# Earlier staging of the output-projection weights across the end of the attention loop and the sample-attention phase

A Trainium2 kernel in raw Bass, reviewed for correctness before it was run.

## The reference

~~~python
import math
import jax, jax.numpy as jnp
from jax import lax
import numpy as np
D_MODEL = 1024
BATCH = 1
SEQ = 2048
DEPTH = 1
DEC_BATCH = 1
DEC_SEQ = 32
PAST_LEN = 512
CHUNK = 64
MIX_WIDTH = D_MODEL
POOL_WIDTH = MIX_WIDTH // 2
POOL_WINDOWS = (2, 4, 8, 16)
POOL_GROUPS = len(POOL_WINDOWS)
POOL_GROUP_WIDTH = POOL_WIDTH // POOL_GROUPS
POOL_HIST = max(POOL_WINDOWS) - 1
SB_WIDTH = MIX_WIDTH - POOL_WIDTH
SB_HEAD_DIM = 64
SB_HEADS = SB_WIDTH // SB_HEAD_DIM
SB_SCALE = 1.0 / math.sqrt(SB_HEAD_DIM)
QBLOCK = 128
D_FF = int(math.ceil(8 * D_MODEL / 3 / 256)) * 256
DEEPNORM_ALPHA = (2 * DEPTH) ** 0.25
DEEPNORM_BETA = (8 * DEPTH) ** -0.25
LN_EPS = 1e-5
kernel_name = "pool_stickbreak_hybrid_stream_step"
def layer_norm(x, gain=None, bias=None):
    xf = x.astype(jnp.float32)
    mu = jnp.mean(xf, axis=-1, keepdims=True)
    xc = xf - mu
    var = jnp.mean(xc * xc, axis=-1, keepdims=True)
    y = xc * lax.rsqrt(var + LN_EPS)
    if gain is not None:
        y = y * gain.astype(jnp.float32) + bias.astype(jnp.float32)
    return y
def multiscale_pool(u_ext, n_hist, w_pool_l, scale_l):
    b, l, c = u_ext.shape
    t = l - n_hist
    uf = u_ext.astype(jnp.float32)
    cs = jnp.concatenate([jnp.zeros((b, 1, c), jnp.float32), jnp.cumsum(uf, axis=1)], axis=1)
    end = n_hist + 1 + jnp.arange(t)
    cs_end = cs[:, n_hist + 1:]
    cur = uf[:, n_hist:]
    groups = []
    for g, w in enumerate(POOL_WINDOWS):
        sl = slice(g * POOL_GROUP_WIDTH, (g + 1) * POOL_GROUP_WIDTH)
        start = jnp.maximum(end - w, 0)
        count = (end - start).astype(jnp.float32)[None, :, None]
        win_sum = cs_end[..., sl] - jnp.take(cs[..., sl], start, axis=1)
        groups.append(win_sum / count - cur[..., sl])
    pooled = jnp.stack(groups, axis=2)
    mixed = jnp.einsum("btgc,gcd->btgd", pooled, w_pool_l.astype(jnp.float32)).reshape(b, t, c)
    return mixed * scale_l.astype(jnp.float32)
def stick_breaking_block(q_blk, q_pos, k, v, k_pos):
    z = jnp.einsum("bqhd,bkhd->bhqk", q_blk.astype(jnp.float32), k.astype(jnp.float32)) * SB_SCALE
    mask = k_pos[None, :] < q_pos[:, None]
    log_1mb = jnp.where(mask, jax.nn.log_sigmoid(-z), 0.0)
    log_a = jax.nn.log_sigmoid(z) + lax.cumsum(log_1mb, axis=3, reverse=True) - log_1mb
    a = jnp.where(mask, jnp.exp(log_a), 0.0)
    return jnp.einsum("bhqk,bkhd->bqhd", a, v.astype(jnp.float32))
def stick_breaking_prompt(q, k, v):
    b, s, h, d = q.shape
    nb = s // QBLOCK
    qb = q.reshape(b, nb, QBLOCK, h, d).transpose(1, 0, 2, 3, 4)
    k_pos = jnp.arange(s)
    def one_block(args):
        blk, i = args
        q_pos = i * QBLOCK + jnp.arange(QBLOCK)
        return stick_breaking_block(blk, q_pos, k, v, k_pos)
    out = lax.map(one_block, (qb, jnp.arange(nb)))
    return out.transpose(1, 0, 2, 3, 4).reshape(b, s, h, d)
def stick_breaking_sample(q, k_all, v_all, n_past):
    t = q.shape[1]
    k_pos = jnp.arange(k_all.shape[1])
    q_pos = n_past + jnp.arange(t)
    return stick_breaking_block(q, q_pos, k_all, v_all, k_pos)
def token_mixers(h, w_in_l, w_pool_l, pool_scale_l, hist):
    b, t, _ = h.shape
    proj = h @ w_in_l
    u = proj[..., :POOL_WIDTH]
    o = POOL_WIDTH
    q = proj[..., o:o + SB_WIDTH].reshape(b, t, SB_HEADS, SB_HEAD_DIM)
    k = proj[..., o + SB_WIDTH:o + 2 * SB_WIDTH].reshape(b, t, SB_HEADS, SB_HEAD_DIM)
    v = proj[..., o + 2 * SB_WIDTH:o + 3 * SB_WIDTH].reshape(b, t, SB_HEADS, SB_HEAD_DIM)
    if hist is None:
        u_ext, n_hist = u, 0
        sb = stick_breaking_prompt(q, k, v)
    else:
        cache_k_l, cache_v_l, pool_l = hist
        u_ext, n_hist = jnp.concatenate([pool_l, u], axis=1), POOL_HIST
        sb = stick_breaking_sample(q, jnp.concatenate([cache_k_l, k], axis=1),
                                   jnp.concatenate([cache_v_l, v], axis=1), cache_k_l.shape[1])
    pool_out = multiscale_pool(u_ext, n_hist, w_pool_l, pool_scale_l)
    mixed = jnp.concatenate([pool_out, sb.reshape(b, t, SB_WIDTH)], axis=-1).astype(h.dtype)
    return mixed, k, v, u_ext[:, -POOL_HIST:]
def run_trunk(x, c, hist, w_ada, b_ada, w_in, w_pool, pool_scale, w_o,
              ln1_g, ln1_b, w_gu, w_down, ln2_g, ln2_b):
    dt = x.dtype
    ks, vs, ps = [], [], []
    cond = jax.nn.silu(c)
    for l in range(DEPTH):
        mod = (cond @ w_ada[l] + b_ada[l]).astype(jnp.float32)[:, None, :]
        sh1, sc1, g1, sh2, sc2, g2 = jnp.split(mod, 6, axis=-1)
        h = (layer_norm(x) * (1.0 + sc1) + sh1).astype(dt)
        layer_hist = None if hist is None else (hist[0][l], hist[1][l], hist[2][l])
        mixed, k, v, pool_state = token_mixers(h, w_in[l], w_pool[l], pool_scale[l], layer_hist)
        mix_out = (mixed @ w_o[l]).astype(jnp.float32)
        x = layer_norm(DEEPNORM_ALPHA * x.astype(jnp.float32) + g1 * mix_out, ln1_g[l], ln1_b[l]).astype(dt)
        h = (layer_norm(x) * (1.0 + sc2) + sh2).astype(dt)
        gu = h @ w_gu[l]
        ff = ((jax.nn.silu(gu[..., :D_FF]) * gu[..., D_FF:]) @ w_down[l]).astype(jnp.float32)
        x = layer_norm(DEEPNORM_ALPHA * x.astype(jnp.float32) + g2 * ff, ln2_g[l], ln2_b[l]).astype(dt)
        ks.append(k)
        vs.append(v)
        ps.append(pool_state)
    return x, jnp.stack(ks), jnp.stack(vs), jnp.stack(ps)
def setup_inputs(seed: int = 0) -> dict:
    key = jax.random.key(seed)
    kk = jax.random.split(key, 20)
    f32 = jnp.float32
    nrm = lambda k, shape: jax.random.normal(k, shape, f32)
    v_col = jnp.concatenate([jnp.ones((POOL_WIDTH + 2 * SB_WIDTH,), f32),
                             jnp.full((SB_WIDTH,), DEEPNORM_BETA, f32)])
    return {
        "x_prompt": nrm(kk[0], (BATCH, SEQ, D_MODEL)),
        "x_sample": nrm(kk[1], (DEC_BATCH, DEC_SEQ, D_MODEL)),
        "cache_k": nrm(kk[2], (DEPTH, DEC_BATCH, PAST_LEN, SB_HEADS, SB_HEAD_DIM)),
        "cache_v": DEEPNORM_BETA * nrm(kk[3], (DEPTH, DEC_BATCH, PAST_LEN, SB_HEADS, SB_HEAD_DIM)),
        "state_pool": nrm(kk[4], (DEPTH, DEC_BATCH, POOL_HIST, POOL_WIDTH)),
        "c_prompt": nrm(kk[5], (BATCH, D_MODEL)),
        "c_sample": nrm(kk[6], (DEC_BATCH, D_MODEL)),
        "w_ada": 0.5 * D_MODEL ** -0.5 * nrm(kk[7], (DEPTH, D_MODEL, 6 * D_MODEL)),
        "b_ada": 0.02 * nrm(kk[8], (DEPTH, 6 * D_MODEL)),
        "w_in": D_MODEL ** -0.5 * nrm(kk[9], (DEPTH, D_MODEL, POOL_WIDTH + 3 * SB_WIDTH)) * v_col,
        "w_pool": POOL_GROUP_WIDTH ** -0.5 * nrm(kk[10], (DEPTH, POOL_GROUPS, POOL_GROUP_WIDTH, POOL_GROUP_WIDTH)),
        "pool_scale": 1.0 + 0.1 * nrm(kk[11], (DEPTH, POOL_WIDTH)),
        "w_o": DEEPNORM_BETA * MIX_WIDTH ** -0.5 * nrm(kk[12], (DEPTH, MIX_WIDTH, D_MODEL)),
        "ln1_g": 1.0 + 0.02 * nrm(kk[13], (DEPTH, D_MODEL)),
        "ln1_b": 0.02 * nrm(kk[14], (DEPTH, D_MODEL)),
        "w_gu": D_MODEL ** -0.5 * nrm(kk[15], (DEPTH, D_MODEL, 2 * D_FF)),
        "w_down": DEEPNORM_BETA * D_FF ** -0.5 * nrm(kk[16], (DEPTH, D_FF, D_MODEL)),
        "ln2_g": 1.0 + 0.02 * nrm(kk[17], (DEPTH, D_MODEL)),
        "ln2_b": 0.02 * nrm(kk[18], (DEPTH, D_MODEL)),
    }
def reference(x_prompt, x_sample, cache_k, cache_v, state_pool, c_prompt, c_sample,
              w_ada, b_ada, w_in, w_pool, pool_scale, w_o, ln1_g, ln1_b,
              w_gu, w_down, ln2_g, ln2_b):
    y_prompt, new_k_prompt, new_v_prompt, new_pool_prompt = run_trunk(
        x_prompt, c_prompt, None, w_ada, b_ada, w_in, w_pool, pool_scale, w_o,
        ln1_g, ln1_b, w_gu, w_down, ln2_g, ln2_b)
    y_sample, new_k_sample, new_v_sample, new_pool_sample = run_trunk(
        x_sample, c_sample, (cache_k, cache_v, state_pool), w_ada, b_ada, w_in, w_pool, pool_scale, w_o,
        ln1_g, ln1_b, w_gu, w_down, ln2_g, ln2_b)
    return (y_prompt, y_sample, new_k_prompt, new_v_prompt, new_pool_prompt,
            new_k_sample, new_v_sample, new_pool_sample)
_drawn_inputs = setup_inputs
def setup_inputs(seed=0):
    import zlib
    import numpy as np
    out = dict(_drawn_inputs(seed))
    spreads = {}
    factors = {'cache_k': 8.0,
     'cache_v': 7.297,
     'state_pool': 4.718,
     'pool_scale': 5.304,
     'ln1_g': 20.531,
     'ln1_b': 21.55,
     'ln2_g': 23.292,
     'ln2_b': 23.719,
     'w_gu': 3.612,
     'w_down': 3.615}
    for name, (base, spread) in spreads.items():
        noise = np.random.default_rng([zlib.crc32(name.encode()), seed]).standard_normal(out[name].shape)
        drawn = base * np.exp(spread * noise) if base else spread * noise
        out[name] = __import__('jax').numpy.asarray(drawn.astype(out[name].dtype))
    for name, factor in factors.items():
        out[name] = (out[name] * factor).astype(out[name].dtype)
    return out
~~~

## The kernel before

This version passed the check below.

Parts that the change does not touch are left out, as marked.

~~~python
import concourse.bass as bass
from concourse import mybir
from contextlib import ExitStack
f32 = mybir.dt.float32
f16 = mybir.dt.float16
bf16 = mybir.dt.bfloat16
i32 = mybir.dt.int32
ALU = mybir.AluOpType
ACT = mybir.ActivationFunctionType
AX = mybir.AxisListType
RMAX = bass.bass_isa.ReduceOp.max
P = 128
D = 1024
KD = D // P
SEQ = 2048
NT = SEQ // P
TS = 32
TOK = SEQ + TS
PAST = 512
HIST = 15
PW = 512
SBW = 512
HD = 64
NH = SBW // HD
NPAIR = NH // 2
FF = 2816
NF = FF // P
BLK = 512
ALPHA = 2.0 ** 0.25
EPS = 1e-5
SCALE = HD ** -0.5
TOP = 14
FAR = -1.0e30
HW = P * KD * 2
SBCOLS = 1056
LN_ROOT = 32.0
def encoder_step(nc, x_prompt, x_sample, cache_k, cache_v, state_pool, c_prompt, c_sample,
                 w_ada, b_ada, w_in, w_pool, pool_scale, w_o, ln1_g, ln1_b,
                 w_gu, w_down, ln2_g, ln2_b,
                 y_prompt, y_sample, new_k_prompt, new_v_prompt, new_pool_prompt,
                 new_k_sample, new_v_sample, new_pool_sample):
    ctx = ExitStack()
    with ctx:
        def sb(name, shape, dt):
            return ctx.enter_context(nc.sbuf_tensor(name, shape, dt))
        def sem(name):
            return ctx.enter_context(nc.semaphore(name))
        q_s_dram = nc.dram_tensor("q_s_dram", (NPAIR, P, TS), f32).ap()
        k_s_dram = nc.dram_tensor("k_s_dram", (NPAIR, P, TS), f32).ap()
        q_hl_dram = nc.dram_tensor("q_hl_dram", (NPAIR, 2, P, SEQ), f16).ap()
        k_hl_dram = nc.dram_tensor("k_hl_dram", (NPAIR, 2, P, SEQ), f16).ap()
        pool_dram = nc.dram_tensor("pool_dram", (4, P, TOK), f32).ap()
        x1_dram = nc.dram_tensor("x1_dram", (TOK, D), f32).ap()
# ... lines 54 to 61 left out
        WORK = 33000
        work = sb("work", [P, WORK], f32)
        ps = ctx.enter_context(nc.psum_tensor("ps", [P, 8, 512], f32))
# ... lines 65 to 71 left out
        C_SGU, C_SWD, C_SWO, C_SMIX = 5, 6, 7, 8
        C_FGU, C_FWD, C_FWO, C_FMIX, C_SHID, C_FHID = 9, 10, 11, 12, 13, 14
        C_F1, C_F2, C_FWOMIX, C_FDOWN = 15, 16, 17, 18
        C_W = 20
        C_EPS = 19
        C_PSCALE = 24
        C_BOUND = 28
        C_POOLMAX = 36
        C_VMAX = 40
        C_TS, C_TF = 64, 72
        C_ZNOW = 61
        C_SPARE = 63
        C_Z = 80
        C_INV = 46
        def c1(i, n=1):
            return col[:, i:i + n]
        A_X = [w32(0, 1024), w32(1024, 1024)]
        A_XH = [w32(2048, 1024), w32(3072, 1024)]
        A_HF = [w32(4096, 1024), w32(5120, 1024)]
        A_WADA = w32(6144, 16384).rearrange("p (s k n) -> p s k n", s=4, k=KD)
        A_BROW = w32(22528, 128)
        A_MROW = w32(22656, 2048)
        A_CROW = w32(26624, 128)
        CT = small[:, 96:112].rearrange("p (b k) -> p b k", b=2)
        A_CSIG = w32(26768, 16)
        A_HISTROW = w32(26784, 512)
        A_STAT = [w32(27296, 16), w32(27312, 16)]
        A_RS = [w32(27328, 4), w32(27332, 4)]
        B_RAW = [w32(6144, 1024), w32(7168, 1024)]
        B_HL = [w16(8192, 2048), w16(9216, 2048)]
        UW = 2112
        B_U = w32(10240, UW)
        B_S = [w32(12352, UW), w32(14464, UW)]
        B_THL = [w16(23360 + 2048 * s, 4096).rearrange("p (h t) -> p h t", h=2) for s in range(2)]
        B_VT = [w32(12352, TOK), w32(14464, TOK)]
        B_STG = [w32(16576, 512), w32(17088, 512)]
        B_WPOOL = w32(17600, 512)
        B_NPOOL = w32(18112, 1024)
        B_QT = [w32(19200, TOK), w32(21280, TOK)]
        B_CV = w32(28700, 2048)
        HIST_T = w32(30748, 60)
        C_Q = [w16(1024 * e, 2048) for e in range(2)]
        C_K = [w16(at, 4096).rearrange("p (h t) -> p h t", h=2) for at in (2048, 24384)]
        C_VHL = w16(4096, 4096).rearrange("p (e i c) -> p e i c", e=2, i=NT)
        PB = 516
        C_PR = w32(6144, 8 * PB)
        C_A = w32(10272, 4096).rearrange("p (s j n) -> p s j n", s=2, j=4)
        C_AT = [w16(14368 + 512 * i, 1024).rearrange("p (h n) -> p h n", h=2) for i in range(4)]
        C_ST = [w32(16416, 512), w32(16928, 512)]
        C_PIECE = [w32(17440, TOK), w32(30810, 2048)]
        C_CK = w32(19520, 2048).rearrange("p (i c) -> p i c", c=512)
        C_CKT = w32(21568, 2048).rearrange("p (h t) -> p h t", h=4)
        C_VRAW = [w32(21568 + D * e, D).rearrange("p (i c) -> p i c", c=HD) for e in range(2)]
        C_QS = w32(23616, 128).rearrange("p (h t) -> p h t", h=4)
        C_KS = w32(23744, 128).rearrange("p (h t) -> p h t", h=4)
        C_VN = w32(23872, 512)
        C_SP = [w32(24384, 548), w32(24932, 548)]
        C_SA = [w32(25480, 544), w32(26024, 544)]
        C_SAT = [w32(26568, 640), w32(27208, 640)]
        C_SST = w32(27848, 128)
        C_OLOW = w32(26568, 512)
        MOD_ROW = w32(27976, 256)
        D_WO = w16(0, 16384).rearrange("p (h k n) -> p h k n", h=2, k=KD)
        D_X = [w32(8192, 1024), w32(9216, 1024)]
        D_R = [w32(10240, 1024), w32(11264, 1024)]
        D_X1 = [w32(12288, 1024), w32(13312, 1024)]
        D_XH = [w32(14336, 1024), w32(15360, 1024)]
        D_RAW = D_X1 + D_XH
        D_HF = [w32(16384, 1024), w32(17408, 1024)]
        D_G1 = w32(18432, 2048).rearrange("p (b n) -> p b n", b=2)
        D_LN1 = w32(20480, 2048).rearrange("p (b n) -> p b n", b=2)
        D_STAT = [w32(22528, 16), w32(22544, 16)]
        D_ONES = w32(22560, P)
        D_REP = w32(16384, 2048).rearrange("p (b k m) -> p b k m", b=2, k=KD)
        E_HID = w16(0, NF * 2 * SBCOLS).rearrange("p (j h t) -> p j h t", j=NF, h=2)
        E0 = NF * SBCOLS
        E_GRAW = w32(E0, 2048).rearrange("p (k w n) -> p k w n", k=KD, w=2)
        E_GHL = [w16(E0 + 2048 + 3072 * s, 4096).rearrange("p (h k w n) -> p h k w n", h=2, k=KD, w=2)
                 for s in range(2)]
        E_DRAW = w32(E0, 1408).rearrange("p (j n) -> p j n", n=P)
        E_DHL = [w16(E0 + 1408 + 2816 * s, 5632).rearrange("p (h j n) -> p h j n", h=2, j=NF)
                 for s in range(2)]
        E1 = E0 + 7168
        E_SIG = w32(E1, 512)
        E_T = w32(E1 + 512, 512)
        E_H = w32(E1 + 1024, 512)
        E_X1 = [w32(E1 + 1536, 1024), w32(E1, 1024)]
        E_STAT = [w32(32980, 16), w32(E1 + 1024, 16)]
# ... lines 160 to 183 left out
        cv_in = sem("cv_in")
        fin_max, fin_ar, fin_set = sem("fin_max"), sem("fin_ar"), sem("fin_set")
        out_small = sem("out_small")
        head_in = [sem("head_in0"), sem("head_in1")]
# ... lines 188 to 192 left out
        z_mm, sg_set, be_set, scan_set, prod_set = (sem("z_mm"), sem("sg_set"), sem("be_set"),
                                                    sem("scan_set"), sem("prod_set"))
        at_mm, at_act, at_dve, av_mm = sem("at_mm"), sem("at_act"), sem("at_dve"), sem("av_mm")
        o_scaled, o_split = sem("o_scaled"), sem("o_split")
        smp_in = sem("smp_in")
        ck_mm, ck_set, sz_mm, ssig, sprod, sat_mm, sat_set, so_mm, so_split = (
            sem("ck_mm"), sem("ck_set"), sem("sz_mm"), sem("ssig"), sem("sprod"), sem("sat_mm"),
            sem("sat_set"), sem("so_mm"), sem("so_split"))
        g1_rep, g1_mm, g1_set = sem("g1_rep"), sem("g1_mm"), sem("g1_set")
        wo_raw = [sem(f"wo_raw{s}") for s in range(4)]
        wo_hi, wo_lo = sem("wo_hi"), sem("wo_lo")
        dx_in = [sem("dx_in0"), sem("dx_in1")]
        ln1_in = sem("ln1_in")
        d_mm, d_mo, d_res, d_aggr1, d_rstd1 = sem("d_mm"), sem("d_mo"), sem("d_res"), sem("d_aggr1"), sem("d_rstd1")
        d_x1, d_aggr2, d_rstd2, d_xhat = sem("d_x1"), sem("d_aggr2"), sem("d_rstd2"), sem("d_xhat")
# ... lines 208 to 233 left out
        BLKS = [(0, BLK), (1, BLK), (2, BLK), (3, BLK), (4, TS)]
# ... lines 235 to 240 left out
        TERMS = [(0, 0), (0, 1), (1, 0)]
        PRW = C_PR.rearrange("p (j s n) -> p j s n", j=4, s=2)
        UNITS = [(b, kc) for b in range(4) for kc in range(b, -1, -1)]
        NU = len(UNITS)
        PASSES = [(0, (0, 1), (0, 1), 0), (1, (0, 2), (0, 4), 16), (1, (1,), (1, 2), 32)]
# ... lines 246 to 258 left out
        PIECES = "agmggmggggmgdddmdo"
        NPIECE = len(PIECES)
        PIECE_N = {"g": 1408, "d": 1408, "o": 2048}
        flat_of = {kind: w[0].rearrange("a b -> (a b)").rearrange("(p n) -> p n", p=P)
                   for kind, w in (("g", w_gu), ("d", w_down), ("o", w_o))}
        MAX_OF = [i for i, kind in enumerate(PIECES) if kind in "gdo"]
        NEW_MAX, ALL_MAX = small[:, 16:16 + len(MAX_OF)], small[:, 66:66 + len(MAX_OF)]
# ... lines 266 to 270 left out
        def _(sp):
# ... lines 272 to 292 left out
            sp.dma_start(A_HISTROW[0:HIST, :], state_pool[0, 0]).then_inc(hist_in, 16)
            sp.dma_start(ln2_rows[:, 0, :], ln2_g[0:1, :].partition_broadcast(P)).then_inc(misc_in, 16)
            sp.dma_start(ln2_rows[:, 1, :], ln2_b[0:1, :].partition_broadcast(P)).then_inc(misc_in, 16)
            sp.dma_start(col[:, C_PSCALE:C_PSCALE + 4],
                         pool_scale[0].rearrange("(g p) -> p g", p=P),
# ... lines 298 to 381 left out
                if kind == "a":
                    ins = sp.dma_start(C_PIECE[0], pool_dram[hp])
                elif kind == "m":
                    ins = sp.dma_start(C_PIECE[s][:, 0:2048].rearrange("p (k n) -> p k n", k=KD),
                                       w_ada_k[:, :, bass.ds(hp * D + 2 * D + 256 * place(i), 256)])
                else:
                    n = PIECE_N[kind]
                    ins = sp.dma_start(C_PIECE[s][:, 0:n],
                                       flat_of[kind][:, bass.ds(hp * (PIECES.count(kind) * n) + place(i) * n, n)])
                ins.then_inc(piece_in[s], 16)
            sp.wait_ge(pool_stored, 64)
            sp.dma_start(C_CK, cache_k[0, 0].rearrange("(i p) h d -> p i (h d)", p=P)).then_inc(smp_in, 16)
            sp.dma_start(C_QS, q_s_dram.rearrange("h p t -> p h t")).then_inc(smp_in, 16)
            sp.dma_start(C_KS, k_s_dram.rearrange("h p t -> p h t")).then_inc(smp_in, 16)
            sp.dma_start(C_VN[0:TS, :], nv_s).then_inc(smp_in, 16)
            def load_head(hp, e):
                sp.wait_ge(av_mm, (hp - 1) * (8 * NU) + 4 * NU * (e + 1))
                sp.wait_ge(v_lo, 2 * (hp - 1) + e + 1)
                load_qk(hp, e)
                load_v(hp, e)
            def load_pair(hp, behind, ahead):
                for i in range(NPIECE):
                    load_piece(hp, i)
                    if i == 3 and behind:
                        load_head(hp, 1)
                    if i == 13 and ahead:
                        load_head(hp + 1, 0)
            load_pair(0, False, True)
            with sp.Fori(1, NPAIR - 1) as hp:
                load_pair(hp, True, True)
            load_pair(NPAIR - 1, True, False)
            sp.wait_ge(so_split, 1)
            w_o_k = w_o[0].rearrange("(k p) n -> k p n", p=P)
            sp.dma_start(D_LN1[:, 0, :], ln1_g[0:1, :].partition_broadcast(P)).then_inc(ln1_in, 16)
            sp.dma_start(D_LN1[:, 1, :], ln1_b[0:1, :].partition_broadcast(P)).then_inc(ln1_in, 16)
            for k in range(KD):
                if k >= 4:
                    sp.wait_ge(wo_lo, k - 3)
                sp.dma_start(D_RAW[k % 4], w_o_k[k]).then_inc(wo_raw[k % 4], 16)
            def load_dx(t, s):
                sp.dma_start(D_X[s], xp_t[t]).then_inc(dx_in[s], 16)
            load_dx(0, 0)
            load_dx(1, 1)
            def load_gu(c):
                for w in range(2):
                    sp.dma_start(E_GRAW[:, :, w, :], w_gu_c[c, w]).then_inc(gu_raw, 16)
            load_gu(0)
            def step_d(t, s):
                sp.wait_ge(d_res, t + 1)
                load_dx(t + 2, s)
                sp.wait_ge(d_x1, t + 1)
                sp.dma_start(x1_t[t], D_X1[s]).then_inc(x1_stored[s], 16)
            with sp.Fori(0, 7) as i:
                for s in range(2):
                    step_d(2 * i + s, s)
            sp.wait_ge(d_res, 15)
            sp.dma_start(D_X[0][0:TS, :], x_sample[0]).then_inc(dx_in[0], 16)
            for t in (14, 15):
                sp.wait_ge(d_x1, t + 1)
                sp.dma_start(x1_t[t], D_X1[t % 2]).then_inc(x1_stored[t % 2], 16)
            sp.wait_ge(d_x1, 17)
            sp.dma_start(x1_dram[SEQ:TOK, :], D_X1[0][0:TS, :]).then_inc(x1_stored[0], 16)
            sp.wait_ge(x1_stored[0], 9 * 16)
            sp.wait_ge(x1_stored[1], 8 * 16)
            def load_dn(c, half):
                sp.dma_start(E_DRAW, w_dn_c[c][:, 11 * half:11 * half + 11, :]).then_inc(wd_raw, 16)
            def x1_in(n, s, tile):
                rows = x1_dram[SEQ:TOK, :] if isinstance(tile, int) and tile == NT else x1_t[tile]
                dst = E_X1[s][0:TS, :] if isinstance(tile, int) and tile == NT else E_X1[s]
                sp.dma_start(dst, rows).then_inc(e_x1[s], 16)
            def y_out(n, s, tile):
# ... lines 453 to 514 left out
        def _(pool):
# ... lines 516 to 540 left out
            def lo_a(t, s, rows=P):
                pool.wait_ge(a_hi, t + 1)
                pool.tensor_tensor(hidden_t[:, t, :, 1, 0:rows], A_HF[s].rearrange("p (k t) -> p k t", k=KD)[:, :, 0:rows],
                                   hidden_t[:, t, :, 0, 0:rows], ALU.subtract).then_inc(a_lo, 1)
            rstd_a(0, 0)
            rstd_a(1, 1)
# ... lines 547 to 565 left out
            all_max(small[:, 47:48], small[:, 43:44]).then_inc(mix_ar, 1)
            with pool.Fori(0, NPAIR) as hp:
                for u in range(2 * NU):
                    b, kc = UNITS[u % NU]
# ... lines 570 to 582 left out
            def lo_d(t, s, rows=P):
                pool.wait_ge(d_hi, t + 1)
                pool.tensor_tensor(hidden_t[:, t, :, 1, 0:rows], D_HF[s].rearrange("p (k t) -> p k t", k=KD)[:, :, 0:rows],
                                   hidden_t[:, t, :, 0, 0:rows], ALU.subtract).then_inc(d_lo, 1)
            rstd_d(d_aggr1, d_rstd1, 1, 0)
            rstd_d(d_aggr2, d_rstd2, 1, 0)
# ... lines 589 to 599 left out
            def lo_hid(m, j, cols, n):
                pool.wait_ge(hid_hi, m + 1)
                pool.tensor_tensor(E_HID[:, j, 1, cols:cols + n], E_H[:, 0:n], E_HID[:, j, 0, cols:cols + n],
                                   ALU.subtract).then_inc(hid_lo, 1)
            def rstd_e(n, s=0):
                pool.wait_ge(e_aggr, n + 1)
# ... lines 606 to 621 left out
        def _(act):
# ... lines 623 to 730 left out
            def evac_at(hp, u, kt, first=False):
# ... lines 732 to 735 left out
                if not first:
                    act.wait_ge(av_mm, m - 3)
                act.activation(C_AT[kt][:, 0, j0:BLK], ps[:, 2 + kt, j0:BLK], ACT.Identity,
                               scale=2.0 ** TOP).then_inc(at_act, 1)
            def v_split(hp, e, first=False):
                act.wait_ge(v_in[e], 16 * hp + 16)
                if not first:
                    act.wait_ge(av_mm, 8 * NU * (hp - 1) + 4 * NU * (e + 1))
                act.activation(C_VHL[:, e, :, 0:HD], C_VRAW[e], ACT.Identity, scale=c1(C_SMIX)).then_inc(v_hi, 1)
            def head_low(hp, u):
# ... lines 746 to 748 left out
                ob = 8 * hp + 4 * (u // NU) + b
                act.wait_ge(av_mm, 8 * NU * hp + 4 * u + 4)
                if not isinstance(ob, int) or ob:
                    act.wait_ge(o_scaled, ob)
                act.activation(C_OLOW[0:HD, :], ps[HD:P, 6 + b % 2, :], ACT.Identity,
                               scale=2.0 ** -TOP).then_inc(o_low, 1)
            def pair(hp, first=False, last=False):
                if not first:
                    act.wait_ge(be_set, 8 * NU * hp)
                    act.activation(c1(C_SPARE), c1(C_NEGHALF), ACT.Identity)
                act.activation(c1(C_ZNOW, 2), col[:, bass.ds(2 * hp + C_Z, 2)], ACT.Identity).then_inc(z_now, 1)
                act.wait_ge(z_now, hp + 1)
                for u in range(2 * NU):
                    for j in range(4):
                        sigmoids(hp, u, j, first)
                        if not (first and u == 0):
                            evac_at(*before(hp, u), j, first and u == 1)
                        if j == 1 and not (first and u < 2):
                            head_low(*before(*before(hp, u)))
                    if u == 8:
                        v_split(hp, 1, first)
                    if u == 18 and not last:
                        v_split(hp + 1, 0)
            act.wait_ge(mix_set, 1)
            v_split(0, 0, True)
            pair(0, True)
            with act.Fori(1, NPAIR - 1) as hp:
                pair(hp)
            pair(NPAIR - 1, False, True)
            for kt in range(4):
                evac_at(NPAIR - 1, 2 * NU - 1, kt)
            head_low(NPAIR - 1, 2 * NU - 1)
            for g in range(2):
                act.wait_ge(sz_mm, g + 1)
                for dst, sc in ((C_SP[g], -SCALE), (C_SA[g], SCALE)):
                    act.activation(dst[:, 0:PAST], ps[:, 2 * g, 0:PAST], ACT.Sigmoid, scale=sc).then_inc(ssig, 1)
                    act.activation(dst[:, PAST:PAST + TS], ps[:, 2 * g + 1, 0:TS], ACT.Sigmoid, scale=sc).then_inc(ssig, 1)
            for k in range(KD):
                act.wait_ge(wo_raw[k % 4], 16 * (k // 4 + 1))
                act.activation(D_WO[:, 0, k, :], D_RAW[k % 4], ACT.Identity, scale=c1(C_SWO)).then_inc(wo_hi, 1)
            def tile_d(t, s, first=False, rows=P, group=0):
                act.wait_ge(d_tr, t + 1)
                if not first:
                    act.wait_ge(d_lo, t - 1)
                modulate(4 + 2 * s, D_HF[s], t, s, 3, group, d_full, rows)
                hi_part(t, D_HF[s], d_full, d_hi, rows)
            tile_d(0, 0, True)
            tile_d(1, 1, True)
            with act.Fori(1, 7) as i:
                for s in range(2):
                    tile_d(2 * i + s, s)
            tile_d(14, 0)
            def gu_split(n, s, used):
                act.wait_ge(gu_raw, 32 * (n + 1))
                if used is not None:
                    act.wait_ge(gu_mm, used)
                act.activation(E_GHL[s][:, 0, :, :, :], E_GRAW, ACT.Identity, scale=c1(C_SGU)).then_inc(gu_hi, 1)
            def hidden(m, j, blk, cols, n):
                act.wait_ge(gu_mm, m + 1)
                if blk < 2:
                    gate = ps[:, 2 * blk, 0:n]
                else:
                    gate = ps[:, 4, 0:n]
                if not isinstance(m, int) or m:
                    act.wait_ge(hid_set, m)
                act.activation(E_SIG[:, 0:n], gate, ACT.Sigmoid, scale=c1(C_F1)).then_inc(sig_set, 1)
                act.wait_ge(hid_set, m + 1)
                act.activation(E_HID[:, j, 0, cols:cols + n], E_H[:, 0:n], ACT.Identity).then_inc(hid_hi, 1)
            def dn_split(n, h, s, used):
# ... lines 818 to 884 left out
        def _(v):
# ... lines 886 to 903 left out
            def ln_a(t, s, first=False, rows=P):
# ... lines 905 to 909 left out
                v.tensor_scalar(A_XH[s][0:rows, :], A_X[s][0:rows, :], A_STAT[s][0:rows, 12:13],
                                A_STAT[s][0:rows, 15:16], ALU.subtract, ALU.mult).then_inc(a_xhat, 1)
            for s in range(2):
                own.done(v.memset(A_STAT[s], 1.0))
# ... lines 914 to 958 left out
            def prep_split(c):
# ... lines 960 to 973 left out
                v.scalar_tensor_tensor(B_HL[s][:, KD * P:2 * KD * P], B_RAW[s], c1(C_W + 2 * s),
                                       B_HL[s][:, 0:KD * P], ALU.mult, ALU.subtract).then_inc(w_lo, 1)
            def pool_rows(g):
                win = 2 ** (g + 1)
# ... lines 978 to 989 left out
                own.done(v.scalar_tensor_tensor(dst[:, first:UW], src[:, first:UW], 1.0 / win,
                                                B_U[:, first:UW], ALU.mult, ALU.subtract))
                step(v.tensor_tensor(dst[:, 16:first], src[:, 16:first], c1(C_INV, win - 1), ALU.mult))
                v.tensor_tensor(dst[:, 16:first], dst[:, 16:first], B_U[:, 16:first],
                                ALU.subtract).then_inc(pooled_set, 1)
            def last_rows(g):
                v.wait_ge(npool_mm, g + 1)
# ... lines 997 to 1001 left out
            def low_part(c, src):
                v.wait_ge(t_hi, c - 3)
                v.scalar_tensor_tensor(B_THL[c % 2][:, 1, :], src[:, 0:SEQ], c1(C_TS + c - 4), B_THL[c % 2][:, 0, :],
                                       ALU.mult, ALU.subtract).then_inc(t_lo, 1)
            def rows_out(c):
                for g in range(5):
# ... lines 1008 to 1057 left out
            def pool_parts(hp):
# ... lines 1059 to 1064 left out
                for n, (src, (hi, lo)) in enumerate(parts):
                    ins = v.scalar_tensor_tensor(lo, src, c1(C_SMIX), hi, ALU.mult, ALU.subtract)
                    if n == 0:
                        own.done(ins)
# ... lines 1069 to 1100 left out
            def evac_at_dve(hp, u, kt, first=False):
# ... lines 1102 to 1105 left out
                v.scalar_tensor_tensor(C_AT[kt][:, 1, j0:BLK], ps[:, 2 + kt, j0:BLK], 2.0 ** TOP,
                                       C_AT[kt][:, 0, j0:BLK], ALU.mult, ALU.subtract).then_inc(at_dve, 1)
            def v_low(hp, e):
                v.wait_ge(v_hi, 2 * hp + e + 1)
                v.scalar_tensor_tensor(C_VHL[:, e, :, HD:P], C_VRAW[e], c1(C_SMIX), C_VHL[:, e, :, 0:HD],
                                       ALU.mult, ALU.subtract).then_inc(v_lo, 1)
            def head_out(hp, u):
                b, kc = UNITS[u % NU]
# ... lines 1114 to 1124 left out
                step(v.tensor_copy(dst[0], st))
                v.tensor_tensor(dst[1], st, dst[0], ALU.subtract).then_inc(o_split, 1)
            def pair(hp, first=False, last=False):
                def back(u, n):
                    return (hp, u - n) if u >= n else (hp - 1, 2 * NU + u - n)
                for u in range(2 * NU):
                    i = u - 1
                    for j in range(4):
                        scan(hp, u, j)
                        if not (first and u == 0):
                            if j == 1 and i >= 1 and PIECES[i - 1] == "m":
                                v.wait_ge(at_act, 8 * NU * hp + 4 * i + 2)
                                piece(hp, i - 1)
                            evac_at_dve(*back(u, 1), j, first and u == 1)
                        if j == 1 and not (first and u < 2):
                            head_out(*back(u, 2))
                    pass_edge(hp, u, first)
                    if u == 8:
                        v_low(hp, 1)
                    if u == 18 and not last:
                        v_low(hp + 1, 0)
                    if 0 <= i < NPIECE and PIECES[i] != "m":
                        piece(hp, i)
                v.wait_ge(piece_free, NPIECE * hp + NPIECE + 2)
                step(v.tensor_tensor(ALL_MAX, ALL_MAX, NEW_MAX, ALU.max))
            v_low(0, 0)
            pair(0, True)
            with v.Fori(1, NPAIR - 1) as hp:
                own.enter(hp, 1, 40)
                pair(hp)
            own.leave(NPAIR - 2)
            pair(NPAIR - 1, False, True)
            for kt in range(4):
                evac_at_dve(NPAIR - 1, 2 * NU - 1, kt)
            head_out(NPAIR - 1, 2 * NU - 1)
            top = small[:, 86:91]
            for m, (kind, n) in enumerate((("g", 8), ("d", 4), ("o", 1))):
                at = [PIECES[i] for i in MAX_OF].index(kind)
                own.done(v.tensor_reduce(top[:, m:m + 1], ALL_MAX[:, at:at + n], AX.X, ALU.max))
            mod_maxima(3, top[:, 3:5]).then_inc(fin_max, 1)
            v.wait_ge(fin_ar, 1)
            top = small[:, 91:96]
            step(mod_scale(3, top[:, 3:5], C_SH2, C_FH2, C_BOUND + 1))
            pow2(top[:, 0:3], c1(C_SGU, 3), c1(C_FGU, 3), 3)
            step(v.tensor_tensor(small[:, 60:61], c1(C_BOUND + 1), top[:, 0:1], ALU.mult))
            step(v.tensor_scalar(small[:, 61:62], small[:, 60:61], LN_ROOT, None, ALU.mult))
            step(v.tensor_tensor(small[:, 62:63], small[:, 61:62], small[:, 61:62], ALU.mult))
            pow2(small[:, 62:63], c1(C_SHID), c1(C_FHID))
            own.done(v.tensor_tensor(c1(C_FWOMIX), c1(C_FWO), c1(C_FMIX), ALU.mult))
            own.done(v.tensor_tensor(c1(C_FDOWN), c1(C_FWD), c1(C_FHID), ALU.mult))
            step(v.tensor_tensor(c1(C_F1), c1(C_FGU), c1(C_FH2), ALU.mult))
            own.done(v.tensor_tensor(c1(C_F2), c1(C_F1), c1(C_SHID), ALU.mult))
            g2 = mod_t[:, 5, :, :].rearrange("p k b -> p (k b)")
            v.tensor_scalar(g2, g2, c1(C_FDOWN), None, ALU.mult).then_inc(fin_set, 1)
            v.wait_ge(fin_set, 1)
            for hp in range(NPAIR):
                v.wait_ge(ck_mm, hp + 1)
                v.tensor_copy(C_CKT[:, hp, :], ps[:, 4 + hp % 2, :]).then_inc(ck_set, 1)
            W1 = PAST + TS
            for g in range(2):
                step(v.memset(C_SP[g][:, W1:W1 + 1], 1.0))
                v.wait_ge(ssig, 4 * (g + 1))
                row = C_SP[g][:, W1 - 1::-1]
                step(v.tensor_tensor_scan(row, row, row, 1.0, ALU.mult, ALU.bypass))
                v.tensor_tensor(C_SA[g][:, 0:W1], C_SA[g][:, 0:W1], C_SP[g][:, 1:W1 + 1],
                                ALU.mult).then_inc(sprod, 1)
            for g in range(2):
                v.wait_ge(sat_mm, g + 1)
                v.tensor_copy(C_SAT[g][:, 0:512], ps[:, 4 + g, :]).then_inc(sat_set, 1)
                v.tensor_copy(C_SAT[g][0:TS, 512:640], ps[0:TS, 6 + g, 0:P]).then_inc(sat_set, 1)
            v.wait_ge(so_mm, 1)
            step(v.tensor_scalar(C_SST, ps[:, 0, 0:P], c1(C_SMIX), None, ALU.mult))
            st = C_SST.rearrange("p (h t) -> p h t", h=4)
            step(v.tensor_copy(hidden_t[:, NT, 4:8, 0, 0:TS], st))
            v.tensor_tensor(hidden_t[:, NT, 4:8, 1, 0:TS], st, hidden_t[:, NT, 4:8, 0, 0:TS],
                            ALU.subtract).then_inc(so_split, 1)
            step(v.memset(D_ONES, 1.0))
            for b in range(2):
                for k in range(KD):
                    v.tensor_scalar(D_REP[:, b, k, :], D_ONES, mod_t[:, 2, k, b:b + 1], None,
                                    ALU.mult).then_inc(g1_rep, 1)
            for b in range(2):
                for n in range(2):
                    v.wait_ge(g1_mm, 2 * b + n + 1)
                    v.tensor_scalar(D_G1[:, b, 512 * n:512 * (n + 1)], ps[:, 4 + 2 * b + n, :], c1(C_FWOMIX), None,
                                    ALU.mult).then_inc(g1_set, 1)
            for k in range(KD):
                v.wait_ge(wo_hi, k + 1)
                v.scalar_tensor_tensor(D_WO[:, 1, k, :], D_RAW[k % 4], c1(C_SWO), D_WO[:, 0, k, :],
                                       ALU.mult, ALU.subtract).then_inc(wo_lo, 1)
            v.wait_ge(ln1_in, 32)
            v.wait_ge(g1_set, 4)
            for s in range(2):
                own.done(v.memset(D_STAT[s], 1.0))
            own.wait()
            def tile_d(t, s, xin, first=False, rows=P, group=0):
                r = slice(0, rows)
                stat = D_STAT[s]
                v.wait_ge(d_mm, t + 1)
                v.tensor_tensor(D_R[s][r, :], ps[r, 2 * s:2 * s + 2, :].rearrange("p a n -> p (a n)"),
                                D_G1[r, group, :], ALU.mult).then_inc(d_mo, 1)
                v.wait_ge(d_mo, t + 1)
                v.wait_ge(dx_in[s], xin)
                v.scalar_tensor_tensor(D_R[s][r, :], D_X[s][r, :], ALPHA, D_R[s][r, :],
                                       ALU.mult, ALU.add).then_inc(d_res, 1)
                v.wait_ge(d_res, t + 1)
                stats(D_R[s], stat, rows, d_aggr1)
                v.wait_ge(d_rstd1, t + 1)
                step(v.scalar_tensor_tensor(D_R[s][r, :], D_R[s][r, :], stat[r, 12:13], D_LN1[r, 0, :],
                                            ALU.subtract, ALU.mult))
                if not first:
                    v.wait_ge(x1_stored[s], xin - 16)
                    v.wait_ge(d_tr, t - 1)
                v.scalar_tensor_tensor(D_X1[s][r, :], D_R[s][r, :], stat[r, 15:16], D_LN1[r, 1, :],
                                       ALU.mult, ALU.add).then_inc(d_x1, 1)
                v.wait_ge(d_x1, t + 1)
                stats(D_X1[s], stat, rows, d_aggr2)
                v.wait_ge(d_rstd2, t + 1)
                v.tensor_scalar(D_XH[s][r, :], D_X1[s][r, :], stat[r, 12:13], stat[r, 15:16],
                                ALU.subtract, ALU.mult).then_inc(d_xhat, 1)
            tile_d(0, 0, 16, True)
            tile_d(1, 1, 16, True)
# ... lines 1247 to 1251 left out
            def gu_low(n, s):
                v.wait_ge(gu_hi, n + 1)
                v.scalar_tensor_tensor(E_GHL[s][:, 1, :, :, :].rearrange("p k w n -> p (k w n)"),
                                       E_GRAW.rearrange("p k w n -> p (k w n)"), c1(C_SGU),
                                       E_GHL[s][:, 0, :, :, :].rearrange("p k w n -> p (k w n)"),
                                       ALU.mult, ALU.subtract).then_inc(gu_lo, 1)
            def hidden(m, blk, n):
                gate = ps[:, 2 * blk, 0:n] if blk < 2 else ps[:, 4, 0:n]
# ... lines 1260 to 1266 left out
            def ln2(n, s=0, rows=P):
# ... lines 1268 to 1276 left out
                step(v.scalar_tensor_tensor(x[r, :], x[r, :], stat[r, 12:13], ln2_rows[r, 0, :],
                                            ALU.subtract, ALU.mult))
                v.scalar_tensor_tensor(x[r, :], x[r, :], stat[r, 15:16], ln2_rows[r, 1, :],
                                       ALU.mult, ALU.add).then_inc(e_y, 1)
            def dn_low(n, h, s):
                v.wait_ge(wd_hi, n + 1)
                parts = [E_DHL[s][:, i, 11 * h:11 * h + 11, :].rearrange("p j n -> p (j n)") for i in range(2)]
                v.scalar_tensor_tensor(parts[1], E_DRAW.rearrange("p j n -> p (j n)"), c1(C_SWD), parts[0],
                                       ALU.mult, ALU.subtract).then_inc(wd_lo, 1)
            def chunk(grp, j, s, last=False, with_ln=False):
                nb, m0, n0 = 2 + grp, 2 * NF * grp, NF * grp
# ... lines 1288 to 1342 left out
        def _(pe):
# ... lines 1344 to 1485 left out
            def weigh(hp, u, kt, first=False):
# ... lines 1487 to 1496 left out
                pe.matmul(ps[0:HD, 6 + b % 2, j0:BLK], C_VHL[:, e, 4 * kc + kt, 0:HD], C_AT[kt][:, 1, j0:BLK],
                          start=False, stop=(kc == 0 and kt == 3), skip_group_check=True).then_inc(av_mm, 1)
            def pair(hp, first=False, last=False):
                for u in range(2 * NU):
# ... lines 1501 to 1527 left out
            pair(0, True)
            with pe.Fori(1, NPAIR - 1) as hp:
                pair(hp)
            pair(NPAIR - 1, False, True)
            pe.wait_ge(smp_in, 64)
            pe.wait_ge(at_dve, 8 * NU * NPAIR)
            for hp in range(NPAIR):
                if hp >= 2:
                    pe.wait_ge(ck_set, hp - 1)
                for i in range(4):
                    mm = pe.transpose(ps[:, 4 + hp % 2, i * P:(i + 1) * P], C_CK[:, i, hp * P:(hp + 1) * P], ident[:, :])
                mm.then_inc(ck_mm, 1)
            pe.wait_ge(ck_set, 4)
            pe.wait_ge(be_set, 8 * NU * NPAIR)
            for g in range(2):
                for i in range(4):
                    h = 4 * g + i
                    r = slice(HD * (h % 2), HD * (h % 2) + HD)
                    o = slice(TS * i, TS * i + TS)
                    pe.matmul(ps[o, 2 * g, 0:PAST], C_QS[r, h // 2, :], C_CKT[r, h // 2, :], start=True, stop=True)
                    pe.matmul(ps[o, 2 * g + 1, 0:TS], C_QS[r, h // 2, :], C_KS[r, h // 2, :], start=True, stop=False)
                    mm = pe.matmul(ps[o, 2 * g + 1, 0:TS], ident_b[0:TS, 0:TS], mask_b[0:TS, 0:TS],
                                   start=False, stop=True)
                mm.then_inc(sz_mm, 1)
            pe.wait_ge(o_scaled, 8 * NPAIR)
            for g in range(2):
                pe.wait_ge(sprod, g + 1)
# ... lines 1555 to 1569 left out
            mm.then_inc(so_mm, 1)
            pe.wait_ge(fin_set, 1)
            for b in range(2):
                for n in range(2):
# ... lines 1574 to 1576 left out
                    mm.then_inc(g1_mm, 1)
            pe.wait_ge(so_split, 1)
            pe.wait_ge(o_split, 8 * NPAIR)
            pe.wait_ge(wo_lo, KD)
            pe.wait_ge(wo_hi, KD)
            pe.wait_ge(g1_set, 4)
            def mix_out(t, s, first=False, rows=P):
                if not first:
                    pe.wait_ge(d_mo, t - 1)
                for n in range(2):
                    for k in range(KD):
                        for xh, wh in TERMS:
                            mm = pe.matmul(ps[0:rows, 2 * s + n, :], hidden_t[:, t, k, xh, 0:rows],
                                           D_WO[:, wh, k, 512 * n:512 * (n + 1)],
                                           start=(k == 0 and (xh, wh) == (0, 0)),
                                           stop=(k == KD - 1 and (xh, wh) == TERMS[-1]))
# ... lines 1593 to 1701 left out
INPUTS = ["x_prompt", "x_sample", "cache_k", "cache_v", "state_pool", "c_prompt", "c_sample",
          "w_ada", "b_ada", "w_in", "w_pool", "pool_scale", "w_o", "ln1_g", "ln1_b",
          "w_gu", "w_down", "ln2_g", "ln2_b"]
OUTPUTS = [(1, SEQ, D), (1, TS, D), (1, 1, SEQ, NH, HD), (1, 1, SEQ, NH, HD), (1, 1, HIST, PW),
           (1, 1, TS, NH, HD), (1, 1, TS, NH, HD), (1, 1, HIST, PW)]
def kernel(**inputs):
# ... lines 1708 to 1712 left out
    for name in INPUTS:
        a = np.ascontiguousarray(inputs[name])
        arrays[f"in_{name}"] = a
        args.append(nc.dram_tensor(f"in_{name}", a.shape, mybir.dt.from_np(a.dtype), kind="ExternalInput").ap())
    for i, shape in enumerate(OUTPUTS):
        args.append(nc.dram_tensor(f"out_{i}", shape, f32, kind="ExternalOutput").ap())
# ... lines 1719 to 1722 left out
~~~

## The change

The change hides the load and hi/lo split of `w_o` behind the sample-attention phase. SP starts fetching `w_o` rows once the prompt attention's last weighted-sum matmul is done, and ACT splits off the high halves as soon as the scale is known. VectorE computes the low halves in three batches, the first two at points where it would otherwise wait for TensorE. The cached-key transposes are evacuated before the final scale computation, so the sample scores can start sooner.

~~~diff
--- before.py
+++ after.py
@@ -409,16 +409,17 @@
             load_pair(0, False, True)
             with sp.Fori(1, NPAIR - 1) as hp:
                 load_pair(hp, True, True)
             load_pair(NPAIR - 1, True, False)
-            sp.wait_ge(so_split, 1)
+            sp.wait_ge(av_mm, 8 * NU * NPAIR)
             w_o_k = w_o[0].rearrange("(k p) n -> k p n", p=P)
-            sp.dma_start(D_LN1[:, 0, :], ln1_g[0:1, :].partition_broadcast(P)).then_inc(ln1_in, 16)
-            sp.dma_start(D_LN1[:, 1, :], ln1_b[0:1, :].partition_broadcast(P)).then_inc(ln1_in, 16)
             for k in range(KD):
                 if k >= 4:
                     sp.wait_ge(wo_lo, k - 3)
                 sp.dma_start(D_RAW[k % 4], w_o_k[k]).then_inc(wo_raw[k % 4], 16)
+            sp.wait_ge(so_split, 1)
+            sp.dma_start(D_LN1[:, 0, :], ln1_g[0:1, :].partition_broadcast(P)).then_inc(ln1_in, 16)
+            sp.dma_start(D_LN1[:, 1, :], ln1_b[0:1, :].partition_broadcast(P)).then_inc(ln1_in, 16)
             def load_dx(t, s):
                 sp.dma_start(D_X[s], xp_t[t]).then_inc(dx_in[s], 16)
             load_dx(0, 0)
             load_dx(1, 1)
@@ -782,8 +783,9 @@
                 act.wait_ge(sz_mm, g + 1)
                 for dst, sc in ((C_SP[g], -SCALE), (C_SA[g], SCALE)):
                     act.activation(dst[:, 0:PAST], ps[:, 2 * g, 0:PAST], ACT.Sigmoid, scale=sc).then_inc(ssig, 1)
                     act.activation(dst[:, PAST:PAST + TS], ps[:, 2 * g + 1, 0:TS], ACT.Sigmoid, scale=sc).then_inc(ssig, 1)
+            act.wait_ge(fin_set, 1)
             for k in range(KD):
                 act.wait_ge(wo_raw[k % 4], 16 * (k // 4 + 1))
                 act.activation(D_WO[:, 0, k, :], D_RAW[k % 4], ACT.Identity, scale=c1(C_SWO)).then_inc(wo_hi, 1)
             def tile_d(t, s, first=False, rows=P, group=0):
@@ -1156,8 +1158,11 @@
             pair(NPAIR - 1, False, True)
             for kt in range(4):
                 evac_at_dve(NPAIR - 1, 2 * NU - 1, kt)
             head_out(NPAIR - 1, 2 * NU - 1)
+            for hp in range(NPAIR):
+                v.wait_ge(ck_mm, hp + 1)
+                v.tensor_copy(C_CKT[:, hp, :], ps[:, 4 + hp % 2, :]).then_inc(ck_set, 1)
             top = small[:, 86:91]
             for m, (kind, n) in enumerate((("g", 8), ("d", 4), ("o", 1))):
                 at = [PIECES[i] for i in MAX_OF].index(kind)
                 own.done(v.tensor_reduce(top[:, m:m + 1], ALL_MAX[:, at:at + n], AX.X, ALU.max))
@@ -1176,23 +1181,27 @@
             own.done(v.tensor_tensor(c1(C_F2), c1(C_F1), c1(C_SHID), ALU.mult))
             g2 = mod_t[:, 5, :, :].rearrange("p k b -> p (k b)")
             v.tensor_scalar(g2, g2, c1(C_FDOWN), None, ALU.mult).then_inc(fin_set, 1)
             v.wait_ge(fin_set, 1)
-            for hp in range(NPAIR):
-                v.wait_ge(ck_mm, hp + 1)
-                v.tensor_copy(C_CKT[:, hp, :], ps[:, 4 + hp % 2, :]).then_inc(ck_set, 1)
             W1 = PAST + TS
+            def wo_low(chunks):
+                for k in chunks:
+                    v.wait_ge(wo_hi, k + 1)
+                    v.scalar_tensor_tensor(D_WO[:, 1, k, :], D_RAW[k % 4], c1(C_SWO), D_WO[:, 0, k, :],
+                                           ALU.mult, ALU.subtract).then_inc(wo_lo, 1)
             for g in range(2):
                 step(v.memset(C_SP[g][:, W1:W1 + 1], 1.0))
                 v.wait_ge(ssig, 4 * (g + 1))
                 row = C_SP[g][:, W1 - 1::-1]
                 step(v.tensor_tensor_scan(row, row, row, 1.0, ALU.mult, ALU.bypass))
                 v.tensor_tensor(C_SA[g][:, 0:W1], C_SA[g][:, 0:W1], C_SP[g][:, 1:W1 + 1],
                                 ALU.mult).then_inc(sprod, 1)
+            wo_low(range(2))
             for g in range(2):
                 v.wait_ge(sat_mm, g + 1)
                 v.tensor_copy(C_SAT[g][:, 0:512], ps[:, 4 + g, :]).then_inc(sat_set, 1)
                 v.tensor_copy(C_SAT[g][0:TS, 512:640], ps[0:TS, 6 + g, 0:P]).then_inc(sat_set, 1)
+            wo_low(range(2, 4))
             v.wait_ge(so_mm, 1)
             step(v.tensor_scalar(C_SST, ps[:, 0, 0:P], c1(C_SMIX), None, ALU.mult))
             st = C_SST.rearrange("p (h t) -> p h t", h=4)
             step(v.tensor_copy(hidden_t[:, NT, 4:8, 0, 0:TS], st))
@@ -1207,12 +1216,9 @@
                 for n in range(2):
                     v.wait_ge(g1_mm, 2 * b + n + 1)
                     v.tensor_scalar(D_G1[:, b, 512 * n:512 * (n + 1)], ps[:, 4 + 2 * b + n, :], c1(C_FWOMIX), None,
                                     ALU.mult).then_inc(g1_set, 1)
-            for k in range(KD):
-                v.wait_ge(wo_hi, k + 1)
-                v.scalar_tensor_tensor(D_WO[:, 1, k, :], D_RAW[k % 4], c1(C_SWO), D_WO[:, 0, k, :],
-                                       ALU.mult, ALU.subtract).then_inc(wo_lo, 1)
+            wo_low(range(4, KD))
             v.wait_ge(ln1_in, 32)
             v.wait_ge(g1_set, 4)
             for s in range(2):
                 own.done(v.memset(D_STAT[s], 1.0))
~~~

## The check

The check is the build for the chip, then a run in the instruction-level simulator with its race detector on. The run must end, and the outputs must be finite and agree with the reference within bounds. The ways it can end:

A. it passes
B. a data race: two accesses to the same memory (SBUF, PSUM or DRAM) that nothing orders, a PSUM bank conflict among them
C. a semaphore race: a wait that different increments can meet, or an increment or clear that is not ordered with a wait and can change what the wait sees
D. deadlock or hang: instructions wait on each other for ever, whether the build finds the cycle, the simulator stops, or the run times out
E. NaN or inf turns up in an output or on the way
F. wrong values: finite, but they differ from the reference by more than the check allows
G. a read of memory that was never written or still holds another tile's data, or an access out of bounds
H. the build refuses the kernel: no space, an operand or instruction that the hardware rules do not allow, or a check of the builder such as low-precision accumulation
I. the chip stops the program with an error

## The review, before the run

**Early DMA into `D_RAW`.** This is the riskiest place. `D_RAW` is words 12288–16384. In the attention phase those words are `C_A` (10272–14368) and `C_AT` (14368–16416). The old guard was `so_split`; the new one is `sp.wait_ge(av_mm, 8 * NU * NPAIR)`.
- NU is 1+2+3+4 = 10, so the threshold is 320. Each pair has 20 units of four `weigh` calls, one increment each: 80 × 4 = 320. The wait is met only by the last matmul that reads `C_AT`.
- The ACT and VectorE writes of `C_AT` precede that matmul, and the transposes reading `C_A` precede those writes.
- `C_ST` starts at 16416, and the sample buffers start at 19520. Neither is touched.

**High halves, `D_WO[:, 0]`, words 0–4096.** They cover `C_Q` and `C_K[0]`. ACT has run the last sigmoids, which depend on the final score matmuls, and `wo_raw` also follows `av_mm` = 320. The other key buffer, at 24384, is not in this range.

**Low halves, `D_WO[:, 1]`, words 4096–8192.** Chunks 0–3 cover `C_VHL`, whose readers are the `weigh` matmuls. Chunks 4–7 cover the start of `C_PR`, dead once the last products have been transposed. VectorE reaches both through `wo_hi`, `wo_raw` and `av_mm`.

**Scale.** `C_SWO` is written by `pow2(top[:, 0:3], c1(C_SGU, 3), ...)`. The old order protected ACT's read through `so_split`. The new `act.wait_ge(fin_set, 1)` replaces that, and later `step` calls settle the write before the `fin_set` increment.

**Raw slot reuse.** Chunk k ≥ 4 waits for `wo_lo` ≥ k-3, so VectorE has finished with the slot's previous chunk. VectorE had waited for `wo_hi`, so ACT has finished too. Each `wo_raw` semaphore goes 16 then 32, and its second DMA cannot start before the first was consumed.

**Deadlock.**
- `wo_low(range(2))` needs `wo_hi` = 2, hence `fin_set` (already raised by VectorE), ACT past its sample sigmoids, and two loads that need only `av_mm`.
- The sigmoids need `sz_mm`, which needs `ck_set` = 4. Those copies now come before the final scales.
- `wo_low(range(2, 4))` needs only the first four loads.
- SP's chunk 7 needs `wo_lo` = 4, reached before VectorE waits for `so_mm`. SP then waits for `so_split`, which VectorE can reach without SP.
- `wo_low(range(4, KD))` finds loads released by `wo_lo` 1 to 4. The count ends at 8, as TensorE expects.

**Moved key copies.** `C_CKT` overlaps `C_VRAW`. The last `v_split` and `v_low` precede the final `weigh` calls, and TensorE's transposes come after those. Banks 4 and 5 are written after `at_dve` = 320, so ACT and VectorE have left them. Slot reuse still waits for `ck_set`.

**Loads after `so_split`.** `D_LN1` (20480–22528) overlaps `C_CK` and `C_CKT`, and stays behind `so_split`. `load_dx` and `load_gu(0)` formerly also followed `wo_lo` = 4, which implied the gate replication was done. They now can overlap it.
- `D_X` is 8192–10240; `E_GRAW` is 23232–25280.
- Replication uses `D_REP` 16384–18432, `D_G1` 18432–20480 and `D_ONES` 22560–22688. All are disjoint from those loads.
- The sample operands under `E_GRAW` are finished when `so_split` rises.

**PSUM.** The new split work touches only SBUF. Banks 4–7 keep the `sat_set` and `g1_set` guards. By the Trainium skill's PSUM page, different engines must not overlap on the same bank and quadrant; no new pair of that kind appears.

**Numerics and initialisation.** Every chunk uses the same operands, scales and dtypes as before. All eight high and low chunks are written before `mix_out`, which waits for both counts at `KD`.

The place deserving least trust is the `av_mm` guard, since parts of the product and transpose code are not shown. The data dependency through transpose, evacuation and weighting closes it.

A 0.89, B 0.05, C 0.01, D 0.02, E 0.01, F 0.01, G 0.005, H 0.004, I 0.001.

Forecast: A.

## The result

The version passed the check.

## Which parts matter

Each of these was run through the same check:

- the change without its part at lines 413 to 416 (from `sp.wait_ge(so_split, 1)`) of the kernel before: deadlocked ("DeadlockException: Deadlock detected! / simulate(): machine quiescent with 33 timeline(s) still parked — deadlock: /   core 0 I-13774: parked on SemWait { wait: SyncWait { sync_type: semaphore, id: 196, ant_name: Some("sat_set"), wait_mode: sem_ge_imm, wait_value: Some(4), wait_reg: None }, receive_overhead_ns: 12 }")
- the change without its part at lines 421 to 421 (from `def load_dx(t, s):`) of the kernel before: failed with a data race ("RaceCondition: Single-core race (core 0) / WRITE(work) without proper synchronization with prior op READ(work) which is PE instruction #4995, but this WRITE is only synchronized with PE instructions through #4980. The current op is SDMA packets on HWDGE queue of SP (qSPDynamicHW) engines 0,1,2,3,4,5,6,7,8,9,10,11,12,13,14,15 (#234 on engine 0). / Prior Instruction I-13784 :  PE Matmult out=[dt.float32@ps_set+32:[[4096, 64], [1, 32]]] in=[dt.float32@work_set+27144:[[33000, 32], [1, 32]], dt.float32@work_set+24000:[[33000, 32], [1, 64]]] start_tensor_calc=")

## Why

**What the change does.** The `w_o` loads and their hi/lo split move in front of the end of sample attention. It holds because SP's old wait on `so_split` was split in two. `sp.wait_ge(av_mm, 8 * NU * NPAIR)` now releases the weights, and `sp.wait_ge(so_split, 1)` comes after the loop and releases everything else. Two runs with a part left out show both halves are needed.

**First half: releasing the weights early.**
- With the part at lines 413 to 416 left out, SP again waits for `so_split` before its first `w_o` load.
- In VectorE's code, `wo_low(range(2))` stands before the `sat_set` copies and well before the `so_split` increment. It waits for `wo_hi`, which ACT raises only after `act.wait_ge(wo_raw[k % 4], ...)`.
- SP has not issued that load, since its `so_split` wait stands first. So SP waits for VectorE, VectorE for ACT, and ACT for SP.
- The tool reports a deadlock with a wait parked on `sat_set` at 4. That is the value the four VectorE copies behind the blocked `wo_low` would produce.

**Is the early release safe for memory?**
- `D_RAW` covers words 12288–16384, which lie in `C_A` (10272–14368) and `C_AT` (14368–16416).
- NU is 10. Each pair has 2 × 10 units of four `weigh` calls, so 80 increments, and NPAIR is 4. The threshold of 320 is therefore the last `weigh` call, the end of the use of `C_AT`.
- A threshold one pair short would be 240 and could load over live attention tiles (not run).
- `D_WO` is 0–8192. Its high half lies on `C_Q` and the first `C_K`. Its low half lies on `C_VHL` and the start of `C_PR`. All are finished by that point, and the race detector accepted the whole run.

**Second half: holding back the rest.**
- With the part at line 421 left out, both the `so_split` wait after the loop and the `D_LN1` loads disappear. SP goes straight on to `load_dx` and `load_gu(0)`.
- The detector reports an SP DMA write racing a TensorE read at word offsets 27144 and 24000. Word 24000 lies in `C_VN` (23872–24384). `E_GRAW` starts at 22 × 1056 = 23232 and runs to 25280, so the writer that fits is `load_gu(0)`.
- The report says the write is synchronised with TensorE only through #4980, and the read is #4995. This fits the code. SP's last `wo_lo` wait is for 4, which comes after VectorE waited for `sat_mm` but before `v.wait_ge(so_mm, 1)`.
- In the kernel before, `so_split` stood in front of all these loads. Here the second wait takes over that role.
- `ln1_in` would also never have reached 32 in that run, but the race came first.

**Slots.** `D_RAW` has four slots. `sp.wait_ge(wo_lo, k - 3)` holds chunks 4 to 7 until `wo_lo` is 1 to 4. `wo_low(range(2))` and `wo_low(range(2, 4))` supply these before VectorE's wait on `so_mm`. `wo_low(range(4, KD))` then brings the total to 8.

**Scale.** ACT now splits the weights right after VectorE's final scale work, while VectorE is still in sample attention. Formerly `wo_raw` implied `so_split`, which stood after `fin_set` in VectorE's order. That implication is gone, and `act.wait_ge(fin_set, 1)` restores the order of `C_SWO` written before read.

**Not settled.** Leaving out `act.wait_ge(fin_set, 1)` was not run. By the shown code nothing else orders ACT's reads of `C_SWO` for chunks 0 to 3 behind its write; those for chunks 4 to 7 also follow it through `wo_lo`. Returning the `C_CKT` copies to their old place was not run either; by code order they are safe where they are now. Several product, transpose and sample lines are left out, so their ordering rests on the passing run.

## On a chip

The pass does not show that the earlier loads shorten the kernel on a chip; nothing shown times it. The load waits do fit the Trainium skill's page "DMA: Bandwidth & Descriptors", because each `wo_raw` semaphore belongs to one slot and is waited on at full multiples of 16.

## The review in hindsight

The forecast was right. Two steps decided it, and the runs bear out both.

The deadlock section walked `wo_low(range(2))` back to loads that "need only `av_mm`". Restoring the old guard in front of those loads produces exactly a deadlock.

The section on loads after `so_split` noted that "The sample operands under `E_GRAW` are finished when `so_split` rises." Removing that wait produces a race on a word inside `C_VN`, under `E_GRAW`.

The review also saw that `load_dx` and `load_gu(0)` had lost an implied order behind the gate replication. It checked the ranges and found them disjoint, which is the right way to close that doubt.

It named the `av_mm` guard as least trusted. The second wait on `so_split` was just as load-bearing.

## What to carry to other kernels

When a DMA is moved ahead of an old wait, list every later transfer in that queue which the old wait also protected, and keep a wait for those that still depend on it, such as those whose destinations overlap live data. Here one wait had covered the `w_o`, `D_LN1`, `load_dx` and `load_gu(0)` loads, and dropping it in front of the last two gave a race. When a consumer's work moves ahead of other work on its engine, check that its producer is not still gated on something that engine does later; here that gave a deadlock.
